# A change to a kernel

A Trainium2 kernel in raw Bass. Each change is traced through the code before it is run; then its result is given, and at the end why.

## The inputs

From the reference program:

~~~python
D_MODEL = 1024
BATCH = 1
SEQ = 512
DEPTH = 1
DEC_BATCH = 8
DEC_SEQ = 8
PAST_LEN = 4096
PAGE_SIZE = 128
N_BRANCH = 4
BR_WIDTH = D_MODEL // 2
SGU_GROUPS = 4
SGU_CHUNK = 128
SGU_GDIM = BR_WIDTH // SGU_GROUPS
LRU_HEADS = 4
LRU_HDIM = BR_WIDTH // LRU_HEADS
CONV_W = 4
LRU_C = 8.0
POOL_WINDOWS = (2, 4, 8, 16)
POOL_GROUPS = len(POOL_WINDOWS)
POOL_GDIM = BR_WIDTH // POOL_GROUPS
POOL_BUF = max(POOL_WINDOWS) - 1
HG_HEADS = 4
HG_DK = BR_WIDTH // HG_HEADS
HG_DV = BR_WIDTH // HG_HEADS
HG_CHUNK = 64
N_MEM = 256
X_HEADS = 4
X_HDIM = D_MODEL // X_HEADS
N_EXPERTS = 16
N_GROUPS = 4
EXPERTS_PER_GROUP = N_EXPERTS // N_GROUPS
TOP_K = 2
D_EXPERT = D_MODEL // 2
DN_ALPHA = (2 * DEPTH) ** 0.25
DN_BETA = (8 * DEPTH) ** -0.25
LN_EPS = 1e-5
RMS_EPS = 1e-6
SPLIT_POINTS = tuple(BR_WIDTH * k for k in range(1, 10))
IN_WIDTH = 9 * BR_WIDTH + N_BRANCH * D_MODEL
kernel_name = 'hybrid_gated_sgu_rglru_pool_hgrn2_moe_step'
~~~

The reference program's inputs, by name, type and shape:

~~~text
x_prompt: float32 [1, 512, 1024]
x_sample: float32 [8, 8, 1024]
mem_prompt: float32 [1, 256, 1024]
cache_mem_k: float32 [1, 8, 256, 4, 256]
cache_mem_v: float32 [1, 8, 256, 4, 256]
state_conv: float32 [1, 8, 3, 512]
state_rglru: float32 [1, 8, 512]
state_pool: float32 [1, 8, 15, 512]
state_hgrn: float32 [1, 8, 4, 128, 128]
ln_in_g: float32 [1024]
ln_in_b: float32 [1024]
w_in: float32 [1, 1024, 8704]
b_in: float32 [1, 8704]
sgu_ln_g: float32 [1, 512]
sgu_ln_b: float32 [1, 512]
sgu_w: float32 [1, 4, 128, 128]
sgu_b: float32 [1, 4, 128]
conv_w: float32 [1, 4, 512]
conv_b: float32 [1, 512]
lru_wr: float32 [1, 4, 128, 128]
lru_br: float32 [1, 512]
lru_wi: float32 [1, 4, 128, 128]
lru_bi: float32 [1, 512]
lru_lambda: float32 [1, 512]
pool_w: float32 [1, 4, 128, 128]
pool_b: float32 [1, 512]
pool_scale: float32 [1, 512]
hgrn_lb: float32 [1, 512]
hgrn_norm_g: float32 [1, 128]
w_branch: float32 [1, 4, 512, 1024]
w_out: float32 [1, 1024, 1024]
x_wq: float32 [1, 1024, 1024]
x_wk: float32 [1, 1024, 1024]
x_wv: float32 [1, 1024, 1024]
x_wo: float32 [1, 1024, 1024]
ln_g: float32 [1, 3, 1024]
ln_b: float32 [1, 3, 1024]
router_w: float32 [1024, 16]
router_b: float32 [16]
e_wg: float32 [1, 16, 1024, 512]
e_wu: float32 [1, 16, 1024, 512]
e_wd: float32 [1, 16, 512, 1024]
~~~

## The kernel

This version passes the check below. Parts that the changes do not touch are left out, as marked.

~~~python
from contextlib import ExitStack
import numpy as np
import concourse.bass as bass
from concourse import mybir
F32 = mybir.dt.float32
I32 = mybir.dt.int32
ALU = mybir.AluOpType
ACT = mybir.ActivationFunctionType
AX = mybir.AxisListType.X
D = 1024
W = 512
TP = 512
NSEQ, LSEQ = 8, 8
TS = NSEQ * LSEQ
T = TP + TS
P = 128
KD = D // P
KW = W // P
TILES = [P] * (TP // P) + [TS]
NT = len(TILES)
HALF = T // 2
PP = HALF * 2 - TP
PH = HALF - PP
NMEM, XH, XD = 256, 4, 256
NE, NG, EPG, DE = 16, 4, 4, 512
ALPHA = 2.0 ** 0.25
LN_EPS, RMS_EPS = 1e-5, 1e-6
CONV_W, POOL_BUF = 4, 15
WINDOWS = (2, 4, 8, 16)
LRU_C = 8.0
LEVELS = (64, 32, 16, 8, 4, 2, 1)
SLOT = 2048
ITEMS = TP // P + NSEQ
MOE_T = 24
GU, GV, GY, GX, GC, GQ, GF, GI, GO, GZ = range(10)
PAR_BIN = 0
PAR_CW = 68
PAR_CB = PAR_CW + CONV_W * KW
PAR_BR, PAR_BI, PAR_LAM, PAR_PB, PAR_PS = (PAR_CB + 4 * k for k in range(1, 6))
PAR_NG = PAR_PS + 4
PAR_N = PAR_NG + 1
C_ID, C_ONE, C_TRI, C_STRI, C_MASK = 0, 128, 256, 384, 512
C_RH = C_MASK + 7 * 128
C_RL = C_RH + T
C_BLK = C_RL + T
C_RC = C_BLK + NSEQ
C_N = C_RC + 4 * 16
# ... lines 48 to 72 left out
    def add(name, bank):
        uses[name] = (bank, count[bank])
        count[bank] += 1
    turn = {"low": 0, "high": 0}
    def low(name):
        add(name, turn["low"] % 4)
        turn["low"] += 1
    def high(name):
        add(name, 4 + turn["high"] % 4)
        turn["high"] += 1
# ... lines 83 to 104 left out
    for item in range(ITEMS + 1):
# ... lines 106 to 125 left out
    moe_base = list(count)
    return uses, merge_base, moe_base
def z_units():
    out = [("go", h) for h in range(KW)] + [(g, j) for j in range(KW) for g in ("xb", "c")]
    out += [(g, j) for j in range(KW) for g in ("yg", "u")] + [("v", t) for t in range(NT)]
    return out
# ... lines 132 to 183 left out
    before = len(plan)
# ... lines 185 to 193 left out
RING = 6
MERGE_LAST = (7, 3, 7, 15, 11, 15)
def trunk(nc, x_p, x_s, mem, ck, cv, st_conv, st_h, st_pool, st_hg, ln_in_g, ln_in_b, w_in, b_in, sgu_g, sgu_b_ln,
# ... lines 197 to 199 left out
    uses, merge_base, moe_base = psum_schedule()
    steps = mixer_steps()
    chunks, first_merge, landed_all = weight_plan()
    moe_landed = landed_all + [0] * RING
    chunk = {name: (slot, value) for name, slot, value, _ in chunks}
    x0_d = nc.dram_tensor("x0_scratch", (T, D), F32, kind="Internal").ap()
    x2_d = nc.dram_tensor("x2_scratch", (T, D), F32, kind="Internal").ap()
    tab_d = nc.dram_tensor("token_of_slot", ((MOE_T + 2) * P, 1), I32, kind="Internal").ap()
    ys_d = nc.dram_tensor("expert_rows", (MOE_T * P, D), F32, kind="Internal").ap()
    with ExitStack() as ctx:
        base = 16512
        def place(name, at, shape, dtype=F32):
            size = int(np.prod(shape[1:]))
            assert base + 4 * (at + size) <= 229344, name
            return nc.alloc_sbuf_tensor_at(name, shape, dtype, offset=base + 4 * at, align_bytes=4)
        def sem(name):
            return ctx.enter_context(nc.semaphore(name))
# ... lines 217 to 235 left out
        x_tok = place("x_tok", 42944, [P, NT, D])
# ... lines 237 to 275 left out
        NRING = 12
        mring = place("mring", 0, [P, NRING, SLOT])
        xg = place("xg", 24576, [P, 2, D])
        xgT = place("xgT", 26624, [P, 2, KD, P])
        hs = place("hs", 28672, [P, 2, DE])
        hT = place("hT", 29696, [P, 2, 4, P])
        y_out = place("y_out", 30720, [P, 2, D])
# ... lines 283 to 285 left out
        c2 = place("c2", 42000, [P, C2_N])
        rbias = place("rbias", 42400, [P, NE])
        cols = place("cols", 42424, [P, 12, 20])
        ints = place("ints", 42664, [P, 5, 8], I32)
        eid = place("eid", 42704, [P, MOE_T], I32)
        eidf = place("eidf", 42728, [P, MOE_T])
        table = place("table", 42752, [P, MOE_T + 2], I32)
        zeros_i = place("zeros_i", 42784, [P, MOE_T + 2], I32)
        bank = [ctx.enter_context(nc.psum_tensor(f"bank{b}", [P, 512], F32)) for b in range(8)]
        full = [sem(f"bank{b}_full") for b in range(8)]
        free = [sem(f"bank{b}_free") for b in range(8)]
        passed = sem("loop_wait_passed")
        landed = [sem(f"ring{k}_landed") for k in range(RING)]
        def acquire(eng, name):
            b, n = uses[name]
            if n:
                eng.wait_ge(free[b], n)
            return bank[b], full[b]
        def loop_wait(eng, semaphore, value):
            eng.wait_ge(semaphore, value)
            eng.sem_inc(passed, 1)
        def attention_item(item):
            if item < TP // P:
                return P, P * item, 0, item == 0
            b = item - TP // P
            return LSEQ, TP + LSEQ * b, (1 + b) % 2, True
        def arrived(eng, name):
            b, n = uses[name]
            eng.wait_ge(full[b], n + 1)
            return bank[b], free[b]
        ld_x, ld_rows, ld_cst, ld_par, ld_raw, ld_small, ld_bias = (
# ... lines 317 to 337 left out
        def w1024(w, c):
            return w[0].rearrange("(k p) n -> p k n", p=P)[:, :, 256 * c:256 * c + 256]
        def slot_k8(k):
            return ring[:, k, :].rearrange("p (k n) -> p k n", k=KD)
        def slot_k4(k):
            return ring[:, k, :].rearrange("p (k n) -> p k n", k=KW)
        def xp_prompt(t, j, at):
            return t[:, j, at:at + TP]
        kv_landed, att_max, att_exp, att_prob = ([sem("memory_set0_landed"), sem("memory_set1_landed")], sem("scores_max"),
                                                 sem("scores_exp"), sem("probabilities"))
        x2_stored, rt_landed, rt_logit, rt_chosen, rt_slots, rt_eid = (
            sem("x2_stored"), sem("router_inputs_landed"), sem("router_scores"), sem("experts_chosen"),
            sem("slots_written"), sem("tile_experts"))
        table_step, xg_idx, xg_landed = sem("slot_table"), sem("gather_index"), [sem("rows0_gathered"), sem("rows1_gathered")]
        ys_stored, yab_landed = [sem("expert_rows0_stored"), sem("expert_rows1_stored")], [sem("pair0_gathered"), sem("pair1_gathered")]
        landed_hi = [sem(f"ring{k}_landed") for k in range(RING, 2 * RING)]
        mlanded = landed + landed_hi
        combined = sem("expert_rows_combined")
        PAR_LOADS, RAW_LOADS, SMALL_LOADS = 9, 4 + NSEQ, 3
        block = ctx.enter_context(nc.Block())
        @block.sync
        def _(sp):
            sp.dma_start(mem_tok[:], mem[0].rearrange("(m p) n -> p m n", p=P)).then_inc(mem_landed, 16)
            def slot_free(n):
                if n >= RING:
                    last = chunks[n - RING][3]
                    if last is None:
                        i, k = divmod(n - RING - first_merge, 6)
                        u = MERGE_LAST[k]
                        b = 2 + u % 2
                        sp.wait_ge(full[b], merge_base[b] + 8 * i + u // 2 + 1)
                    else:
                        b, use = uses[last]
                        sp.wait_ge(full[b], use + 1)
            def load(n, parts):
                slot_free(n)
                for dst, src in parts:
                    sp.dma_start(dst, src).then_inc(landed[chunks[n][1]], 16)
            n = 0
            for w in (x_wk, x_wv):
# ... lines 378 to 380 left out
            def columns(g, at, size):
                return win[:, :, g * W + at:g * W + at + size]
            def pair(n, ga, gb, j):
                s = slot_k8(chunks[n][1])
                load(n, [(s[:, :, 0:P], columns(ga, j * P, P)), (s[:, :, P:2 * P], columns(gb, j * P, P))])
# ... lines 386 to 404 left out
            def merge_parts(br, k):
                s = (first_merge + k) % RING
                if k % 3 == 0:
                    src = w_branch[0, bass.ds(br, 1), :, (k // 3) * 512:(k // 3) * 512 + 512]
                    return slot_k4(s), src.rearrange("a (k p) n -> p (a k) n", p=P)
                c = (k // 3) * 2 + k % 3 - 1
                return slot_k8(s), win[:, :, bass.ds(GZ * W + br * D + 256 * c, 256)]
# ... lines 412 to 414 left out
            with sp.Fori(1, 4) as i:
                for k in range(6):
                    u = MERGE_LAST[k]
                    b = 2 + u % 2
                    loop_wait(sp, full[b], i * 8 + (merge_base[b] - 8 + u // 2 + 1))
                    dst, src = merge_parts(3 - i, k)
                    sp.dma_start(dst, src).then_inc(landed[(first_merge + k) % RING], 16)
            n += 18
            for w in (w_out, x_wq, x_wo):
# ... lines 424 to 426 left out
            assert n == len(chunks)
            def expert_parts(e, u, k):
                s = mring[:, 6 * u + k, :]
                if k < 4:
                    w = (e_wg, e_wu)[k // 2][0, bass.ds(e, 1), :, 256 * (k % 2):256 * (k % 2) + 256]
                    return s.rearrange("p (k n) -> p k n", k=KD), w.rearrange("a (k p) n -> p (a k) n", p=P)
                w = e_wd[0, bass.ds(e, 1), :, 512 * (k - 4):512 * (k - 4) + 512]
                return s.rearrange("p (k n) -> p k n", k=KW), w.rearrange("a (k p) n -> p (a k) n", p=P)
            chunk_bank = (0, 0, 1, 1, 5, 6)
            sp.wait_ge(rt_eid, 1)
            for u in range(2):
                e = sp.value_load(eid[0:1, u:u + 1], min_val=0, max_val=NE - 1)
                for k in range(6):
                    if u == 0:
                        b, use = uses[chunks[len(chunks) - RING + (k - len(chunks)) % RING][3]]
                        sp.wait_ge(full[b], use + 1)
                    dst, src = expert_parts(e, u, k)
                    sp.dma_start(dst, src).then_inc(mlanded[6 * u + k], 16)
            with sp.Fori(1, MOE_T // 2) as i:
                for u in range(2):
                    e = sp.value_load(eid[0:1, bass.ds(i * 2 + u, 1)], min_val=0, max_val=NE - 1)
                    for k in range(6):
                        b = chunk_bank[k]
                        loop_wait(sp, full[b], i * 2 + (moe_base[b] + u - 1))
                        dst, src = expert_parts(e, u, k)
                        sp.dma_start(dst, src).then_inc(mlanded[6 * u + k], 16)
        @block.scalar
        def _(act):
            seen = [0]
            def link(ins):
                seen[0] += 1
                ins.then_inc(act_step, 1)
                act.wait_ge(act_step, seen[0])
            def copy_out(name, dst, cols, rows=P):
                ps, fr = arrived(act, name)
                act.activation(dst, ps[0:rows, cols[0]:cols[1]] if len(dst.shape) == 2 else
                               ps[0:rows, cols[0]:cols[1]].rearrange("p (a b) -> p a b", a=dst.shape[1]),
                               ACT.Copy).then_inc(fr, 1)
            act.dma_start(cst[:], cst_in).then_inc(ld_cst, 16)
            copy_out("par", pc[:, 0:PAR_N], (0, PAR_N))
            copy_out("pst", pst[:], (0, 480))
            ps, fr = arrived(act, "cst")
            for j in range(KW):
                dst = xpad[:, j, 3 + TP:].rearrange("p (b t) -> p b t", b=NSEQ)[:, :, 0:3]
                act.activation(dst, ps[:, 24 * j:24 * j + 24].rearrange("p (b t) -> p b t", b=NSEQ), ACT.Copy)
            act.activation(h0[:], ps[:, 96:128].rearrange("p (a b) -> p a b", a=KW), ACT.Copy).then_inc(fr, 1)
            copy_out("sgw", swT[:], (0, 512))
            copy_out("wbd", sbT[0:TS], (0, 256), TS)
            for k in range(4):
                copy_out(f"memT{k}", memT[:, 2 * k:2 * k + 2, :], (0, 512))
            def deviation(n, rows):
                act.wait_ge(ln_var, n + 1)
                o = 16 * (n % 2)
                act.activation(small[0:rows, o + 15:o + 16], small[0:rows, o + 14:o + 15], ACT.Sqrt).then_inc(ln_std, 1)
# ... lines 481 to 553 left out
            def released(eng, name):
                b, n = uses[name]
                eng.wait_ge(free[b], n + 1)
# ... lines 557 to 600 left out
            def layer_out(n_ln, names, dst):
                for t in range(NT):
                    deviation(n_ln + t, TILES[t])
                for t in range(NT):
                    for s in range(2):
                        copy_out(f"{names}{t}{'ab'[s]}", dst[:, 4 * s:4 * s + 4, t * P:t * P + TILES[t]], (0, 4 * TILES[t]))
# ... lines 607 to 630 left out
            for t in range(NT):
                ps, fr = arrived(act, f"rt{t}")
                if t == 0:
                    act.wait_ge(rt_logit, 1)
                act.activation(rsc[0:TILES[t], 0, NE * t:NE * t + NE], ps[0:TILES[t], 0:NE], ACT.Sigmoid).then_inc(fr, 1)
            def turn_rows(n_expr, u):
                loop_wait(act, full[2], n_expr + (moe_base[2] + 1))
                act.activation(xgT[:, u, 0:4, :], bank[2][:, :].rearrange("p (a b) -> p a b", a=4), ACT.Copy).then_inc(free[2], 1)
            act.wait_ge(full[2], moe_base[2] + 1)
            act.activation(xgT[:, 0, 0:4, :], bank[2][:, :].rearrange("p (a b) -> p a b", a=4), ACT.Copy).then_inc(free[2], 1)
            act.sem_inc(ys_stored[0], 16)
            act.sem_inc(ys_stored[1], 16)
            with act.Fori(0, MOE_T // 2) as i:
                for u in range(2):
                    n = i * 2 + u
                    loop_wait(act, full[0], i * 2 + (moe_base[0] + u + 1))
                    act.activation(hs[:, u, :], bank[0][:, :], ACT.Silu).then_inc(free[0], 1)
                    turn_rows(i * 2 + (u + 1), 1 - u)
                    loop_wait(act, full[4], i * 2 + (moe_base[4] + u + 1))
                    act.activation(hT[:, u], bank[4][:, :].rearrange("p (a b) -> p a b", a=4), ACT.Copy).then_inc(free[4], 1)
                    loop_wait(act, full[5], i * 2 + (moe_base[5] + u + 1))
                    loop_wait(act, ys_stored[u], i * 16 + 16)
                    act.activation(y_out[:, u, 0:512], bank[5][:, :], ACT.Copy).then_inc(free[5], 1)
                    loop_wait(act, free[5], i * 2 + (moe_base[5] + u + 1))
                    loop_wait(act, free[6], i * 2 + (moe_base[6] + u + 1))
                    act.dma_start(ys_d[bass.ds(i * (2 * P) + u * P, P), :], y_out[:, u, :]).then_inc(ys_stored[u], 16)
            for t in range(NT):
                deviation(n_ln + 2 * NT + t, TILES[t])
        @block.tensor
        def _(pe):
            ident = cst[:, C_ID:C_ID + P]
            def mm(out, lhsT, rhs, start, stop):
                return pe.matmul(out, lhsT, rhs, start=start, stop=stop)
            def released(name):
                b, n = uses[name]
                pe.wait_ge(free[b], n + 1)
            def arrived_chunk(name):
                slot, value = chunk[name]
                pe.wait_ge(landed[slot], value)
                return slot
# ... lines 671 to 673 left out
            ps, fu = acquire(pe, "par")
            pe.transpose(ps[:, 0:PAR_N], par[0:PAR_N, :], ident[0:PAR_N, 0:PAR_N]).then_inc(fu, 1)
            pe.wait_ge(ld_raw, 16 * RAW_LOADS)
            ps, fu = acquire(pe, "pst")
# ... lines 678 to 712 left out
            def turn_tokens(name, source, t, ready, value):
                pe.wait_ge(ready, value)
                rows = TILES[t]
                for s in range(2):
                    ps, fu = acquire(pe, f"{name}{t}{'ab'[s]}")
                    for e in range(4):
                        c = 4 * s + e
                        m = pe.transpose(ps[:, rows * e:rows * e + rows], source[0:rows, t, P * c:P * c + P],
                                         ident[0:rows, 0:rows])
                    m.then_inc(fu, 1)
# ... lines 723 to 809 left out
            def level(name, sname, left, right):
                ps, fu = acquire(pe, name)
                for c in range(4):
                    m = mm(ps[:, P * c:P * c + P], left[:, P * c:P * c + P], right[:, P * c:P * c + P], True, True)
                m.then_inc(fu, 1)
                if sname:
                    ps, fu = acquire(pe, sname)
                    mm(ps[0:TS, 0:TS], left[:, TP:T], right[:, TP:T], True, True).then_inc(fu, 1)
            def both(weights, x, names):
                ps, fu = acquire(pe, names[0])
                mm(ps[:, :], weights, x[:, 0:TP], True, True).then_inc(fu, 1)
                ps, fu = acquire(pe, names[1])
                mm(ps[:, 0:TS], weights, x[:, TP:T], True, True).then_inc(fu, 1)
# ... lines 823 to 881 left out
            def token_major(name, x, w, t):
                rows = TILES[t]
                for s in range(2):
                    ps, fu = acquire(pe, f"{name}{t}{'ab'[s]}")
                    for c in range(2):
                        slot = arrived_chunk(f"{w}{2 * s + c}")
                        for k in range(KD):
                            m = mm(ps[0:rows, 256 * c:256 * c + 256], x[:, k, P * t:P * t + rows], slot_k8(slot)[:, k, :],
                                   k == 0, k == KD - 1)
                    m.then_inc(fu, 1)
# ... lines 892 to 985 left out
            m.then_inc(fu, 1)
            def turn_gathered(u):
                for s in range(2):
                    for e in range(4):
                        c = 4 * s + e
                        m = pe.transpose(bank[2 + s][:, P * e:P * e + P], xg[:, u, P * c:P * c + P], ident)
                    m.then_inc(full[2 + s], 1)
            pe.wait_ge(xg_landed[0], 16)
            pe.wait_ge(free[2], moe_base[2])
            pe.wait_ge(free[3], moe_base[3])
            turn_gathered(0)
            with pe.Fori(0, MOE_T // 2) as i:
                for u in range(2):
                    loop_wait(pe, free[2], i * 2 + (moe_base[2] + u + 1))
                    loop_wait(pe, free[3], i * 2 + (moe_base[3] + u + 1))
                    for g in range(2):
                        loop_wait(pe, free[g], i * 2 + (moe_base[g] + u))
                        for c in range(2):
                            k6 = 6 * u + 2 * g + c
                            loop_wait(pe, mlanded[k6], i * 16 + (moe_landed[k6] + 16))
                            w = mring[:, k6, :].rearrange("p (k n) -> p k n", k=KD)
                            for k in range(KD):
                                m = mm(bank[g][:, 256 * c:256 * c + 256], xgT[:, u, k, :], w[:, k, :], k == 0, k == KD - 1)
                        m.then_inc(full[g], 1)
                    loop_wait(pe, xg_landed[1 - u], i * 16 + (16 + 16 * u))
                    turn_gathered(1 - u)
                    loop_wait(pe, free[1], i * 2 + (moe_base[1] + u + 1))
                    loop_wait(pe, free[4], i * 2 + (moe_base[4] + u))
                    for e in range(4):
                        m = pe.transpose(bank[4][:, P * e:P * e + P], hs[:, u, P * e:P * e + P], ident)
                    m.then_inc(full[4], 1)
                    loop_wait(pe, free[4], i * 2 + (moe_base[4] + u + 1))
                    for s in range(2):
                        k6 = 6 * u + 4 + s
                        loop_wait(pe, free[5 + s], i * 2 + (moe_base[5 + s] + u))
                        loop_wait(pe, mlanded[k6], i * 16 + (moe_landed[k6] + 16))
                        w = mring[:, k6, :].rearrange("p (k n) -> p k n", k=KW)
                        for k in range(KW):
                            m = mm(bank[5 + s][:, :], hT[:, u, k, :], w[:, k, :], k == 0, k == KW - 1)
                        m.then_inc(full[5 + s], 1)
        @block.vector
        def _(dve):
            seen = [0]
            def link(ins):
                seen[0] += 1
                ins.then_inc(dve_step, 1)
                dve.wait_ge(dve_step, seen[0])
            def released(name):
                b, n = uses[name]
                dve.wait_ge(free[b], n + 1)
            n_ln = [0]
            def norm_stats(x, rows):
                o = 16 * (n_ln[0] % 2)
                size = x.shape[-1]
                pieces = size // 512
                for k in range(pieces):
                    ins = dve.bn_stats(small[0:rows, o + 6 * k:o + 6 * k + 6], x[:, 512 * k:512 * k + 512])
                    link(ins)
                link(dve.bn_aggr(small[0:rows, o + 12:o + 14], small[0:rows, o:o + 6 * pieces]))
                dve.tensor_scalar(small[0:rows, o + 14:o + 15], small[0:rows, o + 13:o + 14], LN_EPS, None,
                                  ALU.add).then_inc(ln_var, 1)
                n_ln[0] += 1
            def norm_apply(n, x, g, b, rows, done):
                o = 16 * (n % 2)
                dve.wait_ge(ln_std, n + 1)
                link(dve.reciprocal(small[0:rows, o + 14:o + 15], small[0:rows, o + 15:o + 16]))
                link(dve.tensor_scalar(x, x, small[0:rows, o + 12:o + 13], small[0:rows, o + 14:o + 15],
                                       ALU.subtract, ALU.mult))
                link(dve.tensor_tensor(x, x, g[0:rows], ALU.mult))
                dve.tensor_tensor(x, x, b[0:rows], ALU.add).then_inc(done, 1)
            def norm_tiles(get, g, b, done, before=None):
                first = n_ln[0]
                for t in range(NT + 1):
                    if t < NT:
                        if before:
                            before(t)
                        norm_stats(get(t), TILES[t])
                    if t:
                        norm_apply(first + t - 1, get(t - 1), g, b, TILES[t - 1], done)
# ... lines 1065 to 1067 left out
            def cview(col, rows, shape):
                return cst[0:rows, col:col + shape[1]].unsqueeze(1).to_broadcast([rows, shape[0], shape[1]])
# ... lines 1070 to 1150 left out
                        def cut(t, side):
                            return t[:, 0:size].rearrange("p (a u c) -> p a u c", u=2, c=step)[:, :, side, :]
# ... lines 1153 to 1180 left out
            LP, LS = POOL_BUF + TP, POOL_BUF + LSEQ
# ... lines 1182 to 1191 left out
                def prompt(t):
                    return t[:, POOL_BUF:LP]
                def samples(t):
                    return t[:, LP:].rearrange("p (b t) -> p b t", b=NSEQ)[:, :, POOL_BUF:]
# ... lines 1196 to 1237 left out
                def cw(k):
                    return pc[:, PAR_CW + KW * k + j:PAR_CW + KW * k + j + 1]
# ... lines 1240 to 1314 left out
            def freed(name, ins):
                b, n = uses[name]
                ins.then_inc(free[b], 1)
                dve.wait_ge(free[b], n + 1)
            def residual(name, t):
                rows = TILES[t]
                for s in range(2):
                    ps, _ = arrived(dve, f"{name}{t}{'ab'[s]}")
                    x = x_tok[0:rows, t, 512 * s:512 * s + 512]
                    freed(f"{name}{t}{'ab'[s]}", dve.scalar_tensor_tensor(x, x, ALPHA, ps[0:rows, :], ALU.mult, ALU.add))
            def tile_of(t):
                return x_tok[0:TILES[t], t, :]
# ... lines 1327 to 1329 left out
            for item in range(ITEMS + 1):
# ... lines 1331 to 1343 left out
                                        ps[:, 0:4 * r].rearrange("p (a c) -> p a c", a=4)).then_inc(fr, 1)
                if item < ITEMS:
                    released(f"S{item}a")
                    released(f"S{item}b")
                    link(dve.reciprocal(m[:, 8:12], m[:, 4:8]))
                    dve.tensor_tensor(p, p, m[:, 8:12].unsqueeze(2).to_broadcast([rows, XH, NMEM]), ALU.mult).then_inc(att_prob, 1)
            released(f"PT{ITEMS - 1}a")
            released(f"PT{ITEMS - 1}b")
            dve.wait_ge(att_prob, ITEMS)
            dve.memset(rsc[:], 0.0).then_inc(rt_logit, 1)
            dve.wait_ge(ld_rows, 144)
            norm_tiles(tile_of, lng, lnb, ln_out, lambda t: residual("att", t))
            for t in range(NT):
# ... lines 1357 to 1361 left out
            def by(a, size):
                return a.rearrange("p (a c) -> p a c", c=size)
            def first_max(v, mx, out, rest, n):
                link(dve.tensor_tensor(arr["equal"][:, 0:4 * n].rearrange("p (a c) -> p a c", c=4), v,
                                       mx.unsqueeze(2).to_broadcast([P, n, 4]), ALU.is_equal))
                eq = arr["equal"][:, 0:4 * n].rearrange("p (a c) -> p a c", c=4)
                dve.tensor_copy(out[:, :, 0], eq[:, :, 0])
                link(dve.tensor_scalar(rest, eq[:, :, 0], -1.0, 1.0, ALU.mult, ALU.add))
                for k in range(1, 4):
                    link(dve.tensor_tensor(out[:, :, k], eq[:, :, k], rest, ALU.mult))
                    if k < 3:
                        link(dve.tensor_tensor(rest, rest, out[:, :, k], ALU.subtract))
# ... lines 1374 to 1384 left out
            dve.tensor_tensor(by(arr["chosen"], EPG), by(arr["chosen"], EPG),
                              col["gbest"].unsqueeze(2).to_broadcast([P, NT * NG, EPG]), ALU.mult).then_inc(rt_chosen, 1)
            dve.wait_ge(rt_chosen, 1)
            link(dve.tensor_tensor(arr["weight"], arr["score"], arr["chosen"], ALU.mult))
# ... lines 1389 to 1405 left out
            link(dve.tensor_scalar(starts, starts, float(P), 1.0, ALU.mult, ALU.add))
            grid = rsc[0:1, 11:17, :].rearrange("p a b -> p (a b)")[:, 0:MOE_T * NE].rearrange("p (a c) -> p a c", c=NE)
            link(dve.tensor_tensor(grid, c2[0:1, C2_TILE:C2_TILE + MOE_T * NE].rearrange("p (a c) -> p a c", c=NE),
                                   ends[0:1].unsqueeze(1).to_broadcast([1, MOE_T, NE]), ALU.is_ge))
            link(dve.tensor_reduce(eidf[0:1, :], grid, AX, ALU.add))
            link(dve.tensor_scalar(eidf[0:1, :], eidf[0:1, :], float(NE - 1), None, ALU.min))
            dve.tensor_copy(eid[0:1, :], eidf[0:1, :]).then_inc(rt_eid, 1)
            ps, fr = arrived(dve, "pos")
            slot = by(arr["slot"], NE)
            for a, z, rows in ((0, NT - 1, P), (NT - 1, NT, TS)):
                ins = dve.tensor_tensor(slot[0:rows, a:z], by(ps[0:rows, 0:NT * NE], NE)[:, a:z],
                                        starts[0:rows].unsqueeze(1).to_broadcast([rows, z - a, NE]), ALU.add)
                if a == 0:
# ... lines 1419 to 1431 left out
            link(dve.tensor_scalar(col["mx"][:, 0:NT], col["mx"][:, 0:NT], -1.0, None, ALU.add))
            dve.tensor_copy(ints[:, 0, 0:NT], col["mx"][:, 0:NT])
            dve.tensor_copy(ints[:, 1, 0:NT], col["sum"][:, 0:NT])
            dve.tensor_copy(ints[:, 2, 0:NT], c2[:, C2_TOK:C2_TOK + NT]).then_inc(rt_slots, 1)
            dve.wait_ge(full[3], moe_base[3] + 1)
            dve.tensor_copy(xgT[:, 0, 4:8, :], bank[3][:, :].rearrange("p (a b) -> p a b", a=4)).then_inc(free[3], 1)
            with dve.Fori(0, MOE_T // 2) as i:
                for u in range(2):
                    loop_wait(dve, full[1], i * 2 + (moe_base[1] + u + 1))
                    loop_wait(dve, free[0], i * 2 + (moe_base[0] + u + 1))
                    dve.tensor_tensor(hs[:, u, :], hs[:, u, :], bank[1][:, :], ALU.mult).then_inc(free[1], 1)
                    loop_wait(dve, full[3], i * 2 + (moe_base[3] + u + 2))
                    dve.tensor_copy(xgT[:, 1 - u, 4:8, :], bank[3][:, :].rearrange("p (a b) -> p a b", a=4)).then_inc(free[3], 1)
                    loop_wait(dve, full[6], i * 2 + (moe_base[6] + u + 1))
                    loop_wait(dve, ys_stored[u], i * 16 + 16)
                    dve.tensor_copy(y_out[:, u, 512:1024], bank[6][:, :]).then_inc(free[6], 1)
            dve.wait_ge(ld_rows, 176)
            def combine(t):
                rows = TILES[t]
                x = tile_of(t)
                link(dve.tensor_scalar(x, x, ALPHA, None, ALU.mult))
                dve.wait_ge(yab_landed[t % 2], 32 * (t // 2 + 1))
                for y, w in ((ya, "wa"), (yb, "wb")):
                    ins = dve.scalar_tensor_tensor(x, y[0:rows, t % 2, :], col[w][0:rows, t:t + 1], x, ALU.mult, ALU.add)
                    if y is ya:
                        link(ins)
                ins.then_inc(combined, 1)
                dve.wait_ge(combined, t + 1)
            norm_tiles(tile_of, lng, lnb, ln_out, combine)
        @block.gpsimd
        def _(pool):
            def rows_of(ap):
                return ap.unsqueeze(0).broadcast_to([P, ap.shape[0]])
            def load_rows(dst, src, s=None):
                pool.dma_start(dst, rows_of(src)).then_inc(s or ld_rows, 16)
            for t in range(4):
                pool.dma_start(x_tok[:, t, :], x_p[0, P * t:P * t + P, :]).then_inc(ld_x, 16)
            pool.dma_start(x_tok[0:TS, 4, :], x_s.rearrange("b t d -> (b t) d")).then_inc(ld_x, 16)
            load_rows(lng[:], ln_in_g)
            load_rows(lnb[:], ln_in_b)
# ... lines 1472 to 1503 left out
            def released(name):
                b, n = uses[name]
                pool.wait_ge(free[b], n + 1)
            def add_bias(buf, rows, name):
                pool.wait_ge(ld_bias, 32)
                for t in range(NT):
                    released(f"{name}{t}_0")
                    v = buf[0:TILES[t], t, :]
                    pool.tensor_tensor(v, v, rows[0:TILES[t]], ALU.add).then_inc(biased, 1)
# ... lines 1513 to 1527 left out
            LP, LS = POOL_BUF + TP, POOL_BUF + LSEQ
# ... lines 1529 to 1554 left out
            for dst, src in outs:
                pool.dma_start(dst, src).then_inc(out_stored, 16)
            pool.wait_ge(sgu_done, KW)
            pool.wait_ge(v_normed, NT + 2)
            for t in range(NT):
                pool.dma_start(x_tok[0:TILES[t], t, :], x0_d[P * t:P * t + TILES[t], :]).then_inc(ld_x, 16)
            load_rows(lng[:], ln_g[0, 0])
            load_rows(lnb[:], ln_b[0, 0])
# ... lines 1563 to 1578 left out
                if item == 4:
                    pool.wait_ge(ln_out, 2 * NT)
                    load_rows(lng[:], ln_g[0, 1])
                    load_rows(lnb[:], ln_b[0, 1])
                pool.dma_start(kv_k[kset][:], ks.rearrange("(m p) h d -> p m (h d)", p=P)).then_inc(kv_landed[kset], 16)
                pool.dma_start(kv_v[kset][:], vs.rearrange("(m p) h d -> p m (h d)", p=P)).then_inc(kv_landed[kset], 16)
            pool.wait_ge(rt_logit, 1)
            pool.dma_start(c2[:], cst2_in).then_inc(rt_landed, 16)
            pool.dma_start(rbias[:], rows_of(rt_b)).then_inc(rt_landed, 16)
            pool.memset(zeros_i[:], 0).then_inc(zeroed, 1)
            pool.wait_ge(zeroed, 5)
            pool.dma_start(tab_d.rearrange("(p c) a -> p (c a)", p=P), zeros_i[:]).then_inc(table_step, 16)
            for t in range(NT):
                pool.wait_ge(ln_out, 2 * NT + t + 1)
                pool.dma_start(x2_d[P * t:P * t + TILES[t], :], x_tok[0:TILES[t], t, :]).then_inc(x2_stored, 16)
            pool.wait_ge(ln_out, 3 * NT)
            load_rows(lng[:], ln_g[0, 2])
# ... lines 1596 to 1598 left out
            for t in range(NT):
                for k in range(2):
                    rows = TILES[t]
                    pool.indirect_dma_start(tab_d, bass.IndirectOffsetOnAxis(ap=ints[0:rows, k, t:t + 1], axis=0),
                                            ints[0:rows, 2, t:t + 1], None).then_inc(table_step, 16)
            pool.wait_ge(table_step, 16 + 16 * 2 * NT)
            pool.dma_start(table[:], tab_d.rearrange("(c p) a -> p (c a)", p=P), allow_slow_non_contiguous=True).then_inc(table_step, 16)
            pool.wait_ge(table_step, 16 + 16 * (2 * NT + 1))
            pool.wait_ge(x2_stored, 16 * NT)
            def gather(index, u):
                return pool.indirect_dma_start(xg[:, u, :], None, x2_d, bass.IndirectOffsetOnAxis(ap=index, axis=0))
            gather(table[:, 0:1], 0).then_inc(xg_landed[0], 16)
            with pool.Fori(0, MOE_T // 2) as i:
                for u in range(2):
                    loop_wait(pool, full[3], i * 2 + (moe_base[3] + u))
                    pool.tensor_copy(ints[:, 3 + u, 0:1], table[:, bass.ds(i * 2 + (u + 1), 1)]).then_inc(xg_idx, 1)
                    loop_wait(pool, xg_idx, i * 2 + (u + 1))
                    gather(ints[:, 3 + u, 0:1], 1 - u).then_inc(xg_landed[1 - u], 16)
            for u in range(2):
                pool.wait_ge(ys_stored[u], 16 + 16 * (MOE_T // 2))
            for t in range(NT):
                rows = TILES[t]
                if t >= 2:
                    pool.wait_ge(combined, t - 1)
                for k, y in enumerate((ya, yb)):
                    pool.indirect_dma_start(y[0:rows, t % 2, :], None, ys_d,
                                            bass.IndirectOffsetOnAxis(ap=ints[0:rows, k, t:t + 1], axis=0)).then_inc(yab_landed[t % 2], 16)
            for t in range(NT):
                pool.wait_ge(ln_out, 3 * NT + t + 1)
                dst = y_p[0, P * t:P * t + P, :] if t < NT - 1 else y_s.rearrange("b t d -> (b t) d")
                pool.dma_start(dst, x_tok[0:TILES[t], t, :]).then_inc(out_stored, 16)
            pool.wait_ge(out_stored, 16 * (7 + NT))
            pool.wait_ge(hg_stored, 32 * KW)
_INS = ["x_prompt", "x_sample", "mem_prompt", "cache_mem_k", "cache_mem_v", "state_conv", "state_rglru", "state_pool",
# ... lines 1633 to 1636 left out
_OUTS = [(1, TP, D), (NSEQ, LSEQ, D), (1, 1, NMEM, XH, XD), (1, 1, NMEM, XH, XD), (1, 1, CONV_W - 1, W), (1, 1, W),
         (1, 1, POOL_BUF, W), (1, 1, KW, P, P), (1, NSEQ, CONV_W - 1, W), (1, NSEQ, W), (1, NSEQ, POOL_BUF, W),
         (1, NSEQ, KW, P, P), (1, NSEQ, LSEQ, W)]
def kernel(**inputs):
# ... lines 1641 to 1648 left out
    for name, a in named:
        arrays[f"in_{name}_dram"] = a
        args.append(nc.dram_tensor(f"in_{name}_dram", a.shape, _mybir.dt.from_np(a.dtype), kind="ExternalInput").ap())
    for i, shape in enumerate(_OUTS):
        args.append(nc.dram_tensor(f"out_{i}_dram", shape, _mybir.dt.float32, kind="ExternalOutput").ap())
# ... lines 1654 to 1657 left out
~~~

## The check

Each version is built for the chip and then run in the instruction-level simulator with its race detector on. The run must end, and the outputs must be finite and agree with the reference within bounds. A version can fail by a data race, a semaphore race, a deadlock, NaN or inf, wrong values, a read of memory that it has not written, or a refusal by the build. The simulator fills memory that was never written with NaN and refuses most reads of bytes that still belong to an earlier tile. The race detector takes semaphore waits and drains, with what follows from them, as order. Queue order serves between TensorE's matmuls and transposes, except in the row-tile case below; on another engine it does not order a compute instruction's write after an earlier compute instruction's read, whatever the distance. It also counts as data races, when nothing orders them, two engines on one PSUM bank and 32-partition quadrant, reads included; two matmuls from different row tiles of one tiling mode into one bank and quadrant; and two Pool instructions in which different Q7 cores both read or both write the same 16 partitions, the cores being counted from each operand's start partition. A wait on an engine's compute instruction covers its earlier compute instructions. Most reads of SBUF or PSUM bytes last written under another tensor's name are refused, padding included.

## Change 1, to the kernel above

~~~diff
--- before.py
+++ after.py
@@ -289,6 +289,7 @@
         ints = place("ints", 42664, [P, 5, 8], I32)
         eid = place("eid", 42704, [P, MOE_T], I32)
         eidf = place("eidf", 42728, [P, MOE_T])
+        used_tiles = place("used_tiles", 42752, [P, 1], I32)
         table = place("table", 42752, [P, MOE_T + 2], I32)
         zeros_i = place("zeros_i", 42784, [P, MOE_T + 2], I32)
         bank = [ctx.enter_context(nc.psum_tensor(f"bank{b}", [P, 512], F32)) for b in range(8)]
@@ -304,6 +305,9 @@
         def loop_wait(eng, semaphore, value):
             eng.wait_ge(semaphore, value)
             eng.sem_inc(passed, 1)
+        def tiles_used(eng):
+            eng.wait_ge(rt_eid, 1)
+            return eng.value_load(used_tiles[0:1, 0:1], min_val=0, max_val=MOE_T)
         def attention_item(item):
             if item < TP // P:
                 return P, P * item, 0, item == 0
@@ -442,14 +446,16 @@
                         sp.wait_ge(full[b], use + 1)
                     dst, src = expert_parts(e, u, k)
                     sp.dma_start(dst, src).then_inc(mlanded[6 * u + k], 16)
+            used = tiles_used(sp)
             with sp.Fori(1, MOE_T // 2) as i:
                 for u in range(2):
-                    e = sp.value_load(eid[0:1, bass.ds(i * 2 + u, 1)], min_val=0, max_val=NE - 1)
-                    for k in range(6):
-                        b = chunk_bank[k]
-                        loop_wait(sp, full[b], i * 2 + (moe_base[b] + u - 1))
-                        dst, src = expert_parts(e, u, k)
-                        sp.dma_start(dst, src).then_inc(mlanded[6 * u + k], 16)
+                    with sp.If(i * 2 + u < used):
+                        e = sp.value_load(eid[0:1, bass.ds(i * 2 + u, 1)], min_val=0, max_val=NE - 1)
+                        for k in range(6):
+                            b = chunk_bank[k]
+                            loop_wait(sp, full[b], i * 2 + (moe_base[b] + u - 1))
+                            dst, src = expert_parts(e, u, k)
+                            sp.dma_start(dst, src).then_inc(mlanded[6 * u + k], 16)
         @block.scalar
         def _(act):
             seen = [0]
@@ -640,20 +646,22 @@
             act.activation(xgT[:, 0, 0:4, :], bank[2][:, :].rearrange("p (a b) -> p a b", a=4), ACT.Copy).then_inc(free[2], 1)
             act.sem_inc(ys_stored[0], 16)
             act.sem_inc(ys_stored[1], 16)
+            used = tiles_used(act)
             with act.Fori(0, MOE_T // 2) as i:
                 for u in range(2):
-                    n = i * 2 + u
-                    loop_wait(act, full[0], i * 2 + (moe_base[0] + u + 1))
-                    act.activation(hs[:, u, :], bank[0][:, :], ACT.Silu).then_inc(free[0], 1)
-                    turn_rows(i * 2 + (u + 1), 1 - u)
-                    loop_wait(act, full[4], i * 2 + (moe_base[4] + u + 1))
-                    act.activation(hT[:, u], bank[4][:, :].rearrange("p (a b) -> p a b", a=4), ACT.Copy).then_inc(free[4], 1)
-                    loop_wait(act, full[5], i * 2 + (moe_base[5] + u + 1))
-                    loop_wait(act, ys_stored[u], i * 16 + 16)
-                    act.activation(y_out[:, u, 0:512], bank[5][:, :], ACT.Copy).then_inc(free[5], 1)
-                    loop_wait(act, free[5], i * 2 + (moe_base[5] + u + 1))
-                    loop_wait(act, free[6], i * 2 + (moe_base[6] + u + 1))
-                    act.dma_start(ys_d[bass.ds(i * (2 * P) + u * P, P), :], y_out[:, u, :]).then_inc(ys_stored[u], 16)
+                    with act.If(i * 2 + u < used):
+                        n = i * 2 + u
+                        loop_wait(act, full[0], i * 2 + (moe_base[0] + u + 1))
+                        act.activation(hs[:, u, :], bank[0][:, :], ACT.Silu).then_inc(free[0], 1)
+                        turn_rows(i * 2 + (u + 1), 1 - u)
+                        loop_wait(act, full[4], i * 2 + (moe_base[4] + u + 1))
+                        act.activation(hT[:, u], bank[4][:, :].rearrange("p (a b) -> p a b", a=4), ACT.Copy).then_inc(free[4], 1)
+                        loop_wait(act, full[5], i * 2 + (moe_base[5] + u + 1))
+                        loop_wait(act, ys_stored[u], i * 16 + 16)
+                        act.activation(y_out[:, u, 0:512], bank[5][:, :], ACT.Copy).then_inc(free[5], 1)
+                        loop_wait(act, free[5], i * 2 + (moe_base[5] + u + 1))
+                        loop_wait(act, free[6], i * 2 + (moe_base[6] + u + 1))
+                        act.dma_start(ys_d[bass.ds(i * (2 * P) + u * P, P), :], y_out[:, u, :]).then_inc(ys_stored[u], 16)
             for t in range(NT):
                 deviation(n_ln + 2 * NT + t, TILES[t])
         @block.tensor
@@ -994,35 +1002,37 @@
             pe.wait_ge(free[2], moe_base[2])
             pe.wait_ge(free[3], moe_base[3])
             turn_gathered(0)
+            used = tiles_used(pe)
             with pe.Fori(0, MOE_T // 2) as i:
                 for u in range(2):
-                    loop_wait(pe, free[2], i * 2 + (moe_base[2] + u + 1))
-                    loop_wait(pe, free[3], i * 2 + (moe_base[3] + u + 1))
-                    for g in range(2):
-                        loop_wait(pe, free[g], i * 2 + (moe_base[g] + u))
-                        for c in range(2):
-                            k6 = 6 * u + 2 * g + c
+                    with pe.If(i * 2 + u < used):
+                        loop_wait(pe, free[2], i * 2 + (moe_base[2] + u + 1))
+                        loop_wait(pe, free[3], i * 2 + (moe_base[3] + u + 1))
+                        for g in range(2):
+                            loop_wait(pe, free[g], i * 2 + (moe_base[g] + u))
+                            for c in range(2):
+                                k6 = 6 * u + 2 * g + c
+                                loop_wait(pe, mlanded[k6], i * 16 + (moe_landed[k6] + 16))
+                                w = mring[:, k6, :].rearrange("p (k n) -> p k n", k=KD)
+                                for k in range(KD):
+                                    m = mm(bank[g][:, 256 * c:256 * c + 256], xgT[:, u, k, :], w[:, k, :], k == 0, k == KD - 1)
+                            m.then_inc(full[g], 1)
+                        loop_wait(pe, xg_landed[1 - u], i * 16 + (16 + 16 * u))
+                        turn_gathered(1 - u)
+                        loop_wait(pe, free[1], i * 2 + (moe_base[1] + u + 1))
+                        loop_wait(pe, free[4], i * 2 + (moe_base[4] + u))
+                        for e in range(4):
+                            m = pe.transpose(bank[4][:, P * e:P * e + P], hs[:, u, P * e:P * e + P], ident)
+                        m.then_inc(full[4], 1)
+                        loop_wait(pe, free[4], i * 2 + (moe_base[4] + u + 1))
+                        for s in range(2):
+                            k6 = 6 * u + 4 + s
+                            loop_wait(pe, free[5 + s], i * 2 + (moe_base[5 + s] + u))
                             loop_wait(pe, mlanded[k6], i * 16 + (moe_landed[k6] + 16))
-                            w = mring[:, k6, :].rearrange("p (k n) -> p k n", k=KD)
-                            for k in range(KD):
-                                m = mm(bank[g][:, 256 * c:256 * c + 256], xgT[:, u, k, :], w[:, k, :], k == 0, k == KD - 1)
-                        m.then_inc(full[g], 1)
-                    loop_wait(pe, xg_landed[1 - u], i * 16 + (16 + 16 * u))
-                    turn_gathered(1 - u)
-                    loop_wait(pe, free[1], i * 2 + (moe_base[1] + u + 1))
-                    loop_wait(pe, free[4], i * 2 + (moe_base[4] + u))
-                    for e in range(4):
-                        m = pe.transpose(bank[4][:, P * e:P * e + P], hs[:, u, P * e:P * e + P], ident)
-                    m.then_inc(full[4], 1)
-                    loop_wait(pe, free[4], i * 2 + (moe_base[4] + u + 1))
-                    for s in range(2):
-                        k6 = 6 * u + 4 + s
-                        loop_wait(pe, free[5 + s], i * 2 + (moe_base[5 + s] + u))
-                        loop_wait(pe, mlanded[k6], i * 16 + (moe_landed[k6] + 16))
-                        w = mring[:, k6, :].rearrange("p (k n) -> p k n", k=KW)
-                        for k in range(KW):
-                            m = mm(bank[5 + s][:, :], hT[:, u, k, :], w[:, k, :], k == 0, k == KW - 1)
-                        m.then_inc(full[5 + s], 1)
+                            w = mring[:, k6, :].rearrange("p (k n) -> p k n", k=KW)
+                            for k in range(KW):
+                                m = mm(bank[5 + s][:, :], hT[:, u, k, :], w[:, k, :], k == 0, k == KW - 1)
+                            m.then_inc(full[5 + s], 1)
         @block.vector
         def _(dve):
             seen = [0]
@@ -1409,6 +1419,7 @@
                                    ends[0:1].unsqueeze(1).to_broadcast([1, MOE_T, NE]), ALU.is_ge))
             link(dve.tensor_reduce(eidf[0:1, :], grid, AX, ALU.add))
             link(dve.tensor_scalar(eidf[0:1, :], eidf[0:1, :], float(NE - 1), None, ALU.min))
+            dve.tensor_copy(used_tiles[0:1, :], ends[0:1, NE - 1:NE])
             dve.tensor_copy(eid[0:1, :], eidf[0:1, :]).then_inc(rt_eid, 1)
             ps, fr = arrived(dve, "pos")
             slot = by(arr["slot"], NE)
@@ -1435,16 +1446,18 @@
             dve.tensor_copy(ints[:, 2, 0:NT], c2[:, C2_TOK:C2_TOK + NT]).then_inc(rt_slots, 1)
             dve.wait_ge(full[3], moe_base[3] + 1)
             dve.tensor_copy(xgT[:, 0, 4:8, :], bank[3][:, :].rearrange("p (a b) -> p a b", a=4)).then_inc(free[3], 1)
+            used = tiles_used(dve)
             with dve.Fori(0, MOE_T // 2) as i:
                 for u in range(2):
-                    loop_wait(dve, full[1], i * 2 + (moe_base[1] + u + 1))
-                    loop_wait(dve, free[0], i * 2 + (moe_base[0] + u + 1))
-                    dve.tensor_tensor(hs[:, u, :], hs[:, u, :], bank[1][:, :], ALU.mult).then_inc(free[1], 1)
-                    loop_wait(dve, full[3], i * 2 + (moe_base[3] + u + 2))
-                    dve.tensor_copy(xgT[:, 1 - u, 4:8, :], bank[3][:, :].rearrange("p (a b) -> p a b", a=4)).then_inc(free[3], 1)
-                    loop_wait(dve, full[6], i * 2 + (moe_base[6] + u + 1))
-                    loop_wait(dve, ys_stored[u], i * 16 + 16)
-                    dve.tensor_copy(y_out[:, u, 512:1024], bank[6][:, :]).then_inc(free[6], 1)
+                    with dve.If(i * 2 + u < used):
+                        loop_wait(dve, full[1], i * 2 + (moe_base[1] + u + 1))
+                        loop_wait(dve, free[0], i * 2 + (moe_base[0] + u + 1))
+                        dve.tensor_tensor(hs[:, u, :], hs[:, u, :], bank[1][:, :], ALU.mult).then_inc(free[1], 1)
+                        loop_wait(dve, full[3], i * 2 + (moe_base[3] + u + 2))
+                        dve.tensor_copy(xgT[:, 1 - u, 4:8, :], bank[3][:, :].rearrange("p (a b) -> p a b", a=4)).then_inc(free[3], 1)
+                        loop_wait(dve, full[6], i * 2 + (moe_base[6] + u + 1))
+                        loop_wait(dve, ys_stored[u], i * 16 + 16)
+                        dve.tensor_copy(y_out[:, u, 512:1024], bank[6][:, :]).then_inc(free[6], 1)
             dve.wait_ge(ld_rows, 176)
             def combine(t):
                 rows = TILES[t]
@@ -1608,12 +1621,14 @@
             def gather(index, u):
                 return pool.indirect_dma_start(xg[:, u, :], None, x2_d, bass.IndirectOffsetOnAxis(ap=index, axis=0))
             gather(table[:, 0:1], 0).then_inc(xg_landed[0], 16)
+            used = tiles_used(pool)
             with pool.Fori(0, MOE_T // 2) as i:
                 for u in range(2):
-                    loop_wait(pool, full[3], i * 2 + (moe_base[3] + u))
-                    pool.tensor_copy(ints[:, 3 + u, 0:1], table[:, bass.ds(i * 2 + (u + 1), 1)]).then_inc(xg_idx, 1)
-                    loop_wait(pool, xg_idx, i * 2 + (u + 1))
-                    gather(ints[:, 3 + u, 0:1], 1 - u).then_inc(xg_landed[1 - u], 16)
+                    with pool.If(i * 2 + u < used):
+                        loop_wait(pool, full[3], i * 2 + (moe_base[3] + u))
+                        pool.tensor_copy(ints[:, 3 + u, 0:1], table[:, bass.ds(i * 2 + (u + 1), 1)]).then_inc(xg_idx, 1)
+                        loop_wait(pool, xg_idx, i * 2 + (u + 1))
+                        gather(ints[:, 3 + u, 0:1], 1 - u).then_inc(xg_landed[1 - u], 16)
             for u in range(2):
                 pool.wait_ge(ys_stored[u], 16 + 16 * (MOE_T // 2))
             for t in range(NT):
~~~

### Trace

1. The hunks, in order.
 - `place("used_tiles", 42752, [P, 1], I32)`: a new SBUF tensor of one word per partition.
 - `tiles_used(eng)`: waits for `rt_eid` at 1, then does a `value_load` of `used_tiles[0:1, 0:1]` with bounds 0 to 24.
 - SP: the read, then `If(i * 2 + u < used)` around the weight loads into `mring` that signal `mlanded`.
 - ACT: the read, then the same guard around `hs`, `xgT`, `hT`, `y_out` and the store that increments `ys_stored[u]`.
 - PE: the read, then the guard around the matmuls and transposes on banks 0 to 6.
 - DVE: a copy of `ends[0:1, NE - 1:NE]` into `used_tiles`; later the read and the guard around three vector instructions.
 - Pool: the read, then the guard around the index copy and the gather. The waits after the loop are unchanged.

2. Who owns the bytes at word 42752? `eidf` starts at 42728 with 24 words, so it ends at 42752. `used_tiles` occupies 42752 to 42753. The next line, unchanged, is `table = place("table", 42752, [P, MOE_T + 2], I32)`, which occupies 42752 to 42778. `used_tiles[0, 0]` and `table[0, 0]` are therefore the same four bytes of partition 0. `zeros_i` starts at 42784 and does not overlap.

3. Is `used_tiles` written before its first read? DVE issues `dve.tensor_copy(used_tiles[0:1, :], ends[0:1, NE - 1:NE])`, followed by the copy into `eid` with `.then_inc(rt_eid, 1)`. `ends` already feeds the `grid` comparison, which was waited on through `link`. A wait on the `eid` copy covers the earlier copy on the same engine, so `rt_eid` at 1 covers the `used_tiles` write. The copy reads fp32 and writes int32 in SBUF, as the `eid` copy does, and that is legal on VectorE. That side is closed.

4. Who else writes that word? Pool issues `pool.dma_start(table[:], tab_d.rearrange("(c p) a -> p (c a)", p=P), ...)` after `table_step` reaches 16 + 160 = 176. That count includes the ten scatters, whose offsets come from `ints`, written by DVE after `rt_eid`. The line that has Pool wait for `rt_slots` is among those left out. The DMA writes all 26 words of every partition, so it replaces `used_tiles[0, 0]` with the token number of slot 0.

5. Is the SP read ordered against that DMA? SP waits for `rt_eid`, issues twelve loads for u = 0 and 1, then runs `tiles_used(sp)`. Those twelve loads signal `mlanded` before the read, so they do not report it. After the read, SP enters the loop: for i = 1, u = 0, `loop_wait` increments `passed`, and the next load signals `mlanded[0]`. In the printed Pool program, the path to the table DMA waits on `table_step`, and nothing there waits on `passed` or `mlanded`. PE does wait on `mlanded`, but its expert loop starts after the first gather, which itself reads `table`. Nothing printed carries the SP read to Pool before the table DMA.

6. Is there an order the other way, with the table DMA before the SP read? SP's waits up to that point are `rt_eid` and `full[b]` for the last uses of the dense weight chunks. None of them depends on `table_step` or on a gather. The read and the write of the same four bytes are therefore unordered in both directions. The Trainium skill states that engines run in parallel and that unsynchronised access to the same memory is a hazard, so neither engine's queue can help. This is a write-after-read data race.

7. In which sequence do they occur? After `rt_eid`, SP has one more eid read and twelve DMA issues before the `used_tiles` read. Pool must wait for the `pos` results, the column arithmetic and ten scatters to finish before the table DMA starts. The Trainium skill puts a DMA's fixed cost near 2 µs, mostly completion. The SP read very probably comes first and gets the correct count, and the DMA then collides with it. If the order were reversed, the pair would still be unordered.

8. What about the reads on the other engines? Pool runs `tiles_used(pool)` after the wait for `table_step`, which the first gather from `table[:, 0:1]` also relies on, although the wait for 16 + 16 * 11 = 192 covers the ten scatters, the zeroing DMA and the table DMA. Pool thus reads bytes last written under the name `table`, which the check refuses.
 ACT reads after `full[2]` at `moe_base[2] + 1`, DVE after `full[3]`, and PE after `xg_landed[0]`. All three come after the gather and hence after the table DMA. They would read a token number in place of a tile count, and a token number can exceed the bound of 24. This second fault comes just after the table DMA lands.

9. With a correct count, do the guards balance? There are 1152 assignments in tiles of 128 over 16 experts, so at most 9 + 15 = 24 tiles are used and the count is commonly smaller. For a skipped pair (i, u), ACT issues no store, so `ys_stored[u]` gains nothing. Pool still runs `pool.wait_ge(ys_stored[u], 16 + 16 * (MOE_T // 2))`, which needs 208. With 18 tiles in use, each parity would reach 16 + 16 * 9 = 160, and Pool would never pass. This is a later hang, behind the two faults above.

10. Do the first trips inside the guard still agree? For i = 0, u = 0 with the guard true on all engines, PE gathers for u = 1, Pool issues that gather from index 1, and the `full` and `free` counts advance as they did before. SP's loop begins at i = 1, and its first wait on bank 0 needs `moe_base[0] + 1`, which PE supplies on trip 0. The last active trip turns one extra set of rows on PE, ACT, DVE and Pool alike. These counts close as long as every engine holds the same `used`, and step 8 removes that condition. Whether `If` accepts this comparison cannot be told from the printed lines.

11. Weighing. The first fault met is the table DMA overwriting `used_tiles[0, 0]` with SP's `value_load` unordered against it; no printed wait separates the two on any schedule. Next is Pool's read of `used_tiles` after `table` was written over it, which would be refused, and that becomes the first report if the detector does not track register loads. The unreachable `ys_stored` total comes last. The forecast is a failure by data race, with the refused read as the nearest alternative.

Verdict before the run: it fails with a data race (chance of passing: 2 in 100).

### Result

The version failed with a data race.

~~~text
RaceCondition: Single-core race (core 0)
WRITE(table_129) without proper synchronization with prior op READ(used_tiles_128) which is SP_sequencer instruction #165, but this WRITE is only synchronized with SP_sequencer instructions through #140. The current op is SDMA packets on SWDGE queue 0 (qPoolDynamic) engines 0,1,2,3,4,5,6,7,8,9,10,11,12,13,14,15 (#110 on engine 0).
Prior Instruction I-357 :  SP TensorLoad wait:S[tile_experts]>=1 out=[R[SP_tmp_load_used_tiles_128_356]] in=[dt.int32@used_tiles_128_set:[[1, 1], [1, 1]]] 
Current Instruction I-7427 :  PL DMACopy wait:S[slot_table]>=176 out=[dt.int32@table_129_set:[[26, 128], [1, 26], [1, 1]]] in=[dt.int32@token_of_slot_set:[[1, 128], [128, 26], [1, 1]]] queue=qPoolDynamic mode=Copy oob_is_err=True cce_op=AluOpType.bypass single_packet=False ant_dge_precooked=False  update:S[slot_table]+=16
~~~

## Trying a fix

Steps 2, 5 and 6 found it: `used_tiles_128` is read by SP #165, while I-7427, the `table_129` DMA after `slot_table` 176, is synchronized only through SP #140. The count needs bytes of its own, here a spare `ints` word; step 9's unreachable 208 needs waits per active tile.

~~~diff
--- before.py
+++ after.py
@@ -290,5 +290,4 @@
         eid = place("eid", 42704, [P, MOE_T], I32)
         eidf = place("eidf", 42728, [P, MOE_T])
-        used_tiles = place("used_tiles", 42752, [P, 1], I32)
         table = place("table", 42752, [P, MOE_T + 2], I32)
         zeros_i = place("zeros_i", 42784, [P, MOE_T + 2], I32)
@@ -308,5 +307,5 @@
         def tiles_used(eng):
             eng.wait_ge(rt_eid, 1)
-            return eng.value_load(used_tiles[0:1, 0:1], min_val=0, max_val=MOE_T)
+            return eng.value_load(ints[0:1, 3, 7:8], min_val=0, max_val=MOE_T)
         def attention_item(item):
             if item < TP // P:
@@ -1420,5 +1419,5 @@
             link(dve.tensor_reduce(eidf[0:1, :], grid, AX, ALU.add))
             link(dve.tensor_scalar(eidf[0:1, :], eidf[0:1, :], float(NE - 1), None, ALU.min))
-            dve.tensor_copy(used_tiles[0:1, :], ends[0:1, NE - 1:NE])
+            dve.tensor_copy(ints[0:1, 3, 7:8], ends[0:1, NE - 1:NE])
             dve.tensor_copy(eid[0:1, :], eidf[0:1, :]).then_inc(rt_eid, 1)
             ps, fr = arrived(dve, "pos")
@@ -1630,6 +1629,8 @@
                         loop_wait(pool, xg_idx, i * 2 + (u + 1))
                         gather(ints[:, 3 + u, 0:1], 1 - u).then_inc(xg_landed[1 - u], 16)
-            for u in range(2):
-                pool.wait_ge(ys_stored[u], 16 + 16 * (MOE_T // 2))
+            with pool.Fori(0, MOE_T // 2) as i:
+                for u in range(2):
+                    with pool.If(i * 2 + u < used):
+                        loop_wait(pool, ys_stored[u], i * 16 + 32)
             for t in range(NT):
                 rows = TILES[t]
~~~

No printed line writes `ints[0:1, 3, 7:8]` except the new copy, so the count survives and every engine reads the same value. Pool's second loop waits for each store actually issued: 16 initial plus 16 per active trip of that parity. Later increments follow the counted ones through ACT's own waits. The remaining risks are a left-out line that writes all of `ints`, and bank or weight counts that no run has yet exercised with skipped tiles. Chance of passing: 80 in 100.

The patched version passed the check.

The run confirms that the patched version passes as a whole; it was not run on a chip. The move of the count and the new wait loop were not tested apart, so the shortage of `ys_stored` increments was never seen to hang. The patch cures the fault: the count has its own word, and Pool waits only for stores that are issued. The guards stay, so the patch keeps what the change set out to do. The printed gap from 42778 to 42784 was another place for the count, if left-out lines leave it free.

## Why change 1 failed

A write to bytes that another engine reads must be ordered against that read; where the read is to get the older value, as here, the write needs a wait that follows from the read. A different tensor name gives the bytes no separate storage. The rule comes from the check and the message; the Trainium skill's architecture overview calls unsynced concurrent access a real hazard. Among the printed placements of the first kernel, `table` has those words to itself.

A chip would be harmed (not run). Even if SP loads the true count first, ACT, PE, DVE and Pool load after the table DMA and get slot 0's token entry, so the engines would likely disagree on the guards and hang.

The trace in hindsight. The forecast was right, by the true cause. Steps 2, 5 and 6 decided it: shared bytes, then no order either way. Step 7 is false in "one more eid read": after `rt_eid`, `for u in range(2)` runs two `value_load`s of `eid`, one before each six of the twelve loads. Step 10 is false in "PE gathers for u = 1": Pool gathers, and PE transposes the gathered rows. Step 5's printed-path argument left unseen lines open; the message settles it. Step 10's doubt about `If` is settled: the program was built. Step 8's refused read is gone in the patched version, since the count no longer shares a word with `table`. Step 9's fixed total of 208 is gone in the patched version: Pool's second loop waits for `i * 16 + 32` on active trips alone, and so asks for 208 only where all twelve trips of a parity are active.

To carry over. When a change places a new SBUF tensor at a fixed address, compare its words with those of every other tensor; where they are shared, check that waits order each use under one name before the next write under the other. When a change makes work conditional, recount every wait on a total that the skipped work used to supply.
